# A change to a kernel

A Trainium2 kernel in raw Bass. Each change is traced through the code before it is run; then its result is given, and at the end why.

## The inputs

From the reference program:

~~~python
D_MODEL = 1024
BATCH = 1
SEQ = 256
DEPTH = 1
RET_HEADS = 4
RET_QK_DIM = 64
RET_V_DIM = 128
RET_CHUNK = 128
RET_WIDTH = RET_HEADS * RET_V_DIM
MOBA_HEADS = 8
MOBA_HEAD_DIM = 64
MOBA_WIDTH = MOBA_HEADS * MOBA_HEAD_DIM
MOBA_BLOCK = 256
MOBA_TOPK = 3
MOBA_QBLOCK = 64
REL_BUCKETS = 32
REL_MAX_DIST = 128
D_FF = -(-8 * D_MODEL // (3 * 256)) * 256
MIX_WIDTH = RET_WIDTH + MOBA_WIDTH
IN_COLS = 2 * RET_HEADS * RET_QK_DIM + 2 * RET_WIDTH + 3 * MOBA_WIDTH
EPS = 1e-6
ROPE_BASE = 10000.0
kernel_name = "hybrid_retention_moba_sandwich_block"
_drawn_inputs = setup_inputs
def setup_inputs(seed: int = 0) -> dict:
    key = jax.random.key(seed)
    ks = jax.random.split(key, 12)
    f32 = jnp.float32
    def w(k, shape, fan_in):
        return jax.random.normal(k, shape, f32) * fan_in ** -0.5
    def gain(k):
        return 1.0 + 0.02 * jax.random.normal(k, (DEPTH, D_MODEL), f32)
    return {
        "x": jax.random.normal(ks[0], (BATCH, SEQ, D_MODEL), f32),
        "w_in": w(ks[1], (DEPTH, D_MODEL, IN_COLS), D_MODEL),
        "w_out": w(ks[2], (DEPTH, MIX_WIDTH, D_MODEL), MIX_WIDTH),
        "pre_mix_norm": gain(ks[3]),
        "post_mix_norm": gain(ks[4]),
        "pre_ffn_norm": gain(ks[5]),
        "post_ffn_norm": gain(ks[6]),
        "rel_bias": 0.5 * jax.random.normal(ks[7], (REL_BUCKETS, MOBA_HEADS), f32),
        "w_gate": w(ks[8], (DEPTH, D_MODEL, D_FF), D_MODEL),
        "w_up": w(ks[9], (DEPTH, D_MODEL, D_FF), D_MODEL),
        "w_down": w(ks[10], (DEPTH, D_FF, D_MODEL), D_FF),
    }
def setup_inputs(seed=0):
    import zlib
    import numpy as np
    out = dict(_drawn_inputs(seed))
    spreads = {}
    factors = {'post_mix_norm': 3.484, 'pre_ffn_norm': 3.235, 'post_ffn_norm': 4.753}
    for name, (base, spread) in spreads.items():
        noise = np.random.default_rng([zlib.crc32(name.encode()), seed]).standard_normal(out[name].shape)
        drawn = base * np.exp(spread * noise) if base else spread * noise
        out[name] = __import__('jax').numpy.asarray(drawn.astype(out[name].dtype))
    for name, factor in factors.items():
        out[name] = (out[name] * factor).astype(out[name].dtype)
    return out
~~~

## The kernel

This version passes the check below. Parts that the changes do not touch are left out, as marked.

~~~python
import math
from contextlib import ExitStack
import numpy as np
import concourse.bass as bass
from concourse import mybir
F32 = mybir.dt.float32
F32R = mybir.dt.float32r
BF16 = mybir.dt.bfloat16
ALU = mybir.AluOpType
ACT = mybir.ActivationFunctionType
AX_X = mybir.AxisListType.X
P = 128
D = 1024
S = 256
NT = S // P
NK = D // P
RH, RD, RV = 4, 64, 128
MH, MD = 8, 64
MB = MH * MD // P
IN_COLS = 2 * RH * RD + 2 * RH * RV + 3 * MH * MD
DFF = -(-8 * D // (3 * 256)) * 256
EPS = 1e-6
BUCKETS, MAX_DIST = 32, 128
CW = 512
UNIT = 1024
RQK_COL, RV_COL, RG_COL, MQ_COL, MK_COL, MV_COL = range(6)
ORDER = [MQ_COL, MK_COL, MV_COL, RQK_COL, RV_COL, RG_COL]
NG = IN_COLS // CW
UPG = NK * CW // UNIT
KPU = UNIT // CW
N_IN = NG * UPG
WOUT_K = [4, 5, 6, 7, 0, 1, 2, 3]
N_OUT = len(WOUT_K)
FG = 256
NF = DFF // FG
GU = NK * 2 * FG // UNIT
DN = FG * D // (P * UNIT)
PER = GU + DN
RAW = 6
RING = 8
DRING = 4
HALVED = 4
WARM = 10
LEAD = 4
LO_UNITS = {16: [], 17: [20], 18: [21], 19: [22, 23]}
MASKED = 1e30
REV = 2 * P + S // 2
Q_T, K_T, S0, RQK_T = 6, 9, 10, 18
PT_LAG, PV_LAG = 2, 3
RS_SLOT = {19: [0], 20: [1, 2], 21: [3]}
RS_BANK = [0, 0, 1, 0]
RPV_SLOT = {21: [0, 1], 22: [2, 3]}
MIX_T = 22
def backwards(ap):
    *outer, (step, n) = [list(d) for d in ap.ap]
    return bass.AP(ap.tensor, ap.offset + (n - 1) * step, [*outer, [-step, n]])
def hybrid_layer(nc, xt, x, g_post_mix, g_pre_ffn, g_post_ffn, rel_bias,
                 w_in, w_out, w_gu, w_dn, ident_c, rope_c, decay_c, bucket_c, bias_row, out):
    with ExitStack() as ctx:
        def sb(name, shape, dt=F32, scope=ctx):
            return scope.enter_context(nc.sbuf_tensor(name, shape, dt))
        def sem(name):
            return ctx.enter_context(nc.semaphore(name))
        raw = sb("raw", [P, RAW, UNIT])
        w_hi = sb("w_hi", [P, RING, UNIT], F32R)
        w_lo = sb("w_lo", [P, RING, UNIT], F32R)
        a_hi = sb("a_hi", [P, NK, S], F32R)
        a_lo = sb("a_lo", [P, NK, S], F32R)
        m_hi = sb("m_hi", [P, NK, S], F32R)
        m_lo = sb("m_lo", [P, NK, S], F32R)
        xs = sb("xs", [P, NT, D])
        xg = sb("xg", [P, NT, D])
# ... lines 73 to 84 left out
        RET_ = 4
        FACTORS = [(what, t) for what in (X_, RET_, MIX_, X1_, F_) for t in range(NT)]
        with ExitStack() as attn:
# ... lines 88 to 96 left out
            with ExitStack() as early:
                qn = sb("qn", [P, NT, CW], scope=early)
                kn = sb("kn", [P, NT, CW], scope=early)
                xT = sb("xT", [P, NK + NK * S], scope=early)
                rel = sb("rel", [BUCKETS + 1, MH], scope=early)
                bucket = sb("bucket", [BUCKETS + 1, REV], scope=early)
# ... lines 103 to 127 left out
        bank01 = ctx.enter_context(nc.psum_tensor("bank01", [P, 2, CW], F32))
        bank23 = ctx.enter_context(nc.psum_tensor("bank23", [P, 2, CW], F32))
        bank45 = ctx.enter_context(nc.psum_tensor("bank45", [P, 2, CW], F32))
        bank67 = ctx.enter_context(nc.psum_tensor("bank67", [P, 2, CW], F32))
# ... lines 132 to 137 left out
        def pg(g):
            return bank45 if isinstance(g, int) and g == 1 else bank01
        def pt(g):
            return bank01 if isinstance(g, int) and g == 0 else bank45
        pf = [bank67, bank23]
        raw_half = [sem(f"raw_half{i}") for i in range(HALVED)]
        raw_loaded = [sem(f"raw_loaded{i}") for i in range(RAW)]
        warmed = sem("warmed")
        hi_half = sem("hi_half")
        lo_half = sem("lo_half")
        hi_ready = sem("hi_ready")
        lo_ready = sem("lo_ready")
        w_used = sem("w_used")
        d_used = sem("d_used")
        xt_loaded = [sem(f"xt_loaded{i}") for i in range(NK // KPU)]
        xt_first = sem("xt_first")
        x_loaded = [sem(f"x_loaded{t}") for t in range(NT)]
        gm_loaded = sem("gm_loaded")
        gp_loaded = sem("gp_loaded")
        gf_loaded = sem("gf_loaded")
        ident_loaded = sem("ident_loaded")
        rope_loaded = sem("rope_loaded")
        decay_loaded = sem("decay_loaded")
        rel_loaded = sem("rel_loaded")
        rel_one = sem("rel_one")
        brow_done = sem("brow_done")
        brow_ready = sem("brow_ready")
        brow_stored = sem("brow_stored")
        bias_loaded = sem("bias_loaded")
        x_hi = sem("x_hi")
        x_lo = sem("x_lo")
        sq_done = sem("sq_done")
        stat = sem("stat")
        var_ready = sem("var_ready")
        half_ready = sem("half_ready")
        rstd_ready = sem("rstd_ready")
        nq_ready = sem("nq_ready")
        proj_done = sem("proj_done")
        q_nat = sem("q_nat")
        k_nat = sem("k_nat")
        v_nat = sem("v_nat")
        rv_nat = sem("rv_nat")
        rot_ready = sem("rot_ready")
        gate_ready = sem("gate_ready")
        q_turned = sem("q_turned")
        k_turned = sem("k_turned")
        r_turned = sem("r_turned")
        qT_ready = sem("qT_ready")
        kT_ready = sem("kT_ready")
        kT_odd = sem("kT_odd")
        kz_zeroed = sem("kz_zeroed")
        rqz_zeroed = sem("rqz_zeroed")
        rT_ready = sem("rT_ready")
        s_done = sem("s_done")
        l_ready = sem("l_ready")
        p_ready = sem("p_ready")
        pt_done = sem("pt_done")
        pT_ready = sem("pT_ready")
# ... lines 196 to 225 left out
        def gu_n(g, s):
            return N_IN + N_OUT + GU + PER * (g - 1) + s
        def dn_n(g, j):
            if isinstance(g, int) and g == NF - 1:
                return N_IN + N_OUT + GU + PER * g + j
            return N_IN + N_OUT + GU + PER * g + GU + j
        assert PER == RAW
        def gain(k):
            return xT[:, k:k + 1]
        def x_block(k):
            return xT[:, NK + k * S:NK + (k + 1) * S]
        def wait_x_block(eng, k):
            if k == 0:
                eng.wait_ge(xt_first, 16)
            elif k == 1 or k % KPU == 0:
                eng.wait_ge(xt_loaded[k // KPU], 16)
        def wait_raw(eng, n, rounds=0):
            eng.wait_ge(raw_loaded[n % RAW], 16 * rounds + 16 * (n // RAW + 1))
        def wait_factor(eng, what, t):
            eng.wait_ge(rstd_ready, FACTORS.index((what, t)) + 1)
        def wait_projection(eng, group, t):
            if t == 0:
                eng.wait_ge(proj_done, group + 1)
            else:
                eng.wait_ge(w_used, UPG * (group + 1))
        def wait_mixer(eng, t, c):
            if (t, c) == (1, 1):
                eng.wait_ge(w_used, N_IN + N_OUT)
            else:
                eng.wait_ge(wm_done, 2 * t + c + 1)
        def wait_gate_up(eng, g, t):
            if t == 0:
                eng.wait_ge(gu_done, g + 1)
            else:
                eng.wait_ge(w_used, GU * g + (N_IN + N_OUT + GU))
        def wait_down(eng, g, t):
            if t == 0:
                eng.wait_ge(dn_done, g + 1)
            else:
                eng.wait_ge(d_used, DN * g + DN)
        block = ctx.enter_context(nc.Block())
        @block.sync
        def _(sp):
            def load(n, slot, src):
                if not (isinstance(n, int) and n < RAW):
                    sp.wait_ge(lo_ready, n - RAW + 1)
                sp.dma_start(raw[:, slot, :], src).then_inc(raw_loaded[slot], 16)
            def load_x(k0, k1, done):
                a, b = (NK + k0 * S if k0 else 0), NK + k1 * S
                sp.dma_start(xT[:, a:b], xt[:, a:b]).then_inc(done, 16)
            for n in range(N_IN):
                if 5 <= n < 5 + NT:
                    sp.dma_start(xs[:, n - 5, :], x[(n - 5) * P:(n - 4) * P, :]).then_inc(x_loaded[n - 5], 16)
                if n == 6:
                    sp.dma_start(ident[:, :], ident_c).then_inc(ident_loaded, 16)
                if n < HALVED:
                    for i in range(KPU):
                        sp.dma_start(raw[:, n, i * CW:(i + 1) * CW], w_in[n][:, i * CW:(i + 1) * CW]
                                     ).then_inc(raw_half[n] if i == 0 else raw_loaded[n], 16)
                        if n == 0:
                            load_x(i, i + 1, xt_first if i == 0 else xt_loaded[0])
                        elif i == 0:
                            load_x(KPU * n, KPU * (n + 1), xt_loaded[n])
                elif n < NK // KPU:
                    load_x(KPU * n, KPU * (n + 1), xt_loaded[n])
                    load(n, n % RAW, w_in[n])
                else:
                    load(n, n % RAW, w_in[n])
                if n == 12:
                    sp.dma_start(rope[:, :, :, :], rope_c).then_inc(rope_loaded, 16)
                if n == 15:
                    sp.dma_start(decay[:, :, :], decay_c).then_inc(decay_loaded, 16)
                if n == 16:
                    sp.dma_start(gp[:, :], g_pre_ffn.broadcast_to([P, D])).then_inc(gp_loaded, 16)
                if n == 18:
                    sp.dma_start(gm[:, :], g_post_mix.broadcast_to([P, D])).then_inc(gm_loaded, 16)
            for i in range(N_OUT):
                load(N_IN + i, (N_IN + i) % RAW, w_out[i])
            base = N_IN + N_OUT
            for s in range(GU):
                load(base + s, (base + s) % RAW, w_gu[s])
            def group(g, n0):
                for s in range(GU):
                    load(gu_n(g, s), (n0 + s) % RAW, w_gu[GU * g + s])
                for j in range(DN):
                    load(dn_n(g - 1, j), (n0 + GU + j) % RAW, w_dn[DN * (g - 1) + j])
            group(1, gu_n(1, 0))
            group(2, gu_n(2, 0))
# ... lines 314 to 327 left out
        def _(pool):
            def factor(i):
                what, t = FACTORS[i]
                src = rms4[:, t, :] if what == RET_ else va[:, what, t:t + 1]
                dst = rs4[:, t, :] if what == RET_ else rstd[:, what, t:t + 1]
                pool.wait_ge(var_ready, i + 1)
                pool.tensor_tensor(dst, src, half[:, 0:src.shape[1]], ALU.pow).then_inc(rstd_ready, 1)
# ... lines 335 to 346 left out
            pool.wait_ge(brow_stored, 16)
            pool.wait_ge(x_lo, NK)
            pool.dma_start(bias[:, :, :], bass.AP(bias_row.tensor, 0, [[1, P], [REV, MH], [1, S]])
                           ).then_inc(bias_loaded, 16)
# ... lines 351 to 355 left out
                pool.wait_ge(rqz_zeroed, odd + 1)
            for what in (RET_, MIX_):
                for t in range(NT):
                    factor(FACTORS.index((what, t)))
            for c in range(2):
                cols = slice(c * CW, (c + 1) * CW)
                pool.wait_ge(mixn_ready, c + 1)
                pool.tensor_tensor(xs[:, 0, cols], xs[:, 0, cols], mix[:, 0, cols], ALU.add
                                   ).then_inc(x1_ready[0], 1)
            for t in range(NT):
                factor(FACTORS.index((X1_, t)))
            for t in range(NT):
                factor(FACTORS.index((F_, t)))
        @block.scalar
        def _(act):
            def hi_in(n):
                wait_raw(act, n)
                if n >= RING:
                    act.wait_ge(w_used, n - RING + 1)
                act.activation(w_hi[:, n % RING, :], raw[:, n % RAW, :], ACT.Copy).then_inc(hi_ready, 1)
            squared = [0]
            def squares(what, t, c, src):
                if squared[0]:
                    act.wait_ge(sq_done, squared[0])
                squared[0] += 1
                act.activation(junk[:, 0:CW], src, ACT.Square, scale=1.0 / math.sqrt(D),
                               accum_out=ms[:, what, t, c:c + 1]).then_inc(sq_done, 1)
            act.dma_start(bucket[:, :], bucket_c).then_inc(rel_loaded, 16)
            act.dma_start(rel[0:BUCKETS, :], rel_bias).then_inc(rel_loaded, 16)
            act.wait_ge(half_ready, 1)
            act.activation(warm[:, :], half[:, :], ACT.Copy).then_inc(warmed, 1)
            for i in range(NK // KPU):
                for k in range(KPU * i, KPU * (i + 1)):
                    if i < HALVED:
                        cols = slice(k % KPU * CW, (k % KPU + 1) * CW)
                        if k % KPU == 0:
                            act.wait_ge(raw_half[i], 16)
                        else:
                            wait_raw(act, i)
                        act.activation(w_hi[:, i, cols], raw[:, i, cols], ACT.Copy
                                       ).then_inc(hi_half if k % KPU == 0 else hi_ready, 1)
                    wait_x_block(act, k)
                    act.activation(a_hi[:, k, :], x_block(k), ACT.Copy, scale=gain(k)).then_inc(x_hi, 1)
            def rows_out(dst, group, scale, done):
                for t in range(NT):
                    wait_projection(act, group, t)
                    act.activation(dst[:, t, :], pj[group % 2][:, t, :], ACT.Copy,
                                   scale=scale(t)).then_inc(done, 1)
            def turned_out(dst, src, turned, done, order=lambda ap: ap):
                for t in range(NT):
                    act.wait_ge(turned, t + 1)
                    act.activation(dst[:, :, t * P:(t + 1) * P],
                                   order(src[:, t, :].rearrange("p (b i) -> p b i", i=P)), ACT.Copy
                                   ).then_inc(done, 1)
            def r_x(t):
                return rstd[:, X_, t:t + 1]
            for u in range(N_IN):
                if 0 <= u - (S0 + 1) < MH:
                    h = u - (S0 + 1)
                    act.wait_ge(l_ready, h + 1)
                    for t, (a, b) in enumerate([(0, P), (P, 3 * P)]):
                        act.activation(pr[:, h % 3, a:b], pr[:, h % 3, a:b], ACT.Exp,
                                       bias=lmin[:, t, h:h + 1], scale=-1.0,
                                       accum_out=esum[:, t, h:h + 1]).then_inc(p_ready, 1)
                if u == Q_T + 1:
                    turned_out(qT, wk, q_turned, qT_ready, order=backwards)
                if u == K_T + 1:
                    for t in range(NT):
                        act.wait_ge(k_turned, t + 1)
                        act.activation(kz[0:64, 0:MH:2, t * P:(t + 1) * P],
# ... lines 426 to 478 left out
            def mixer_squares(t, c):
                wait_mixer(act, t, c)
                squares(MIX_, t, c, pm[t][:, c, :])
            def a_hi_part(t, c):
                act.wait_ge(hg_turned, 2 * t + c + 1)
                act.activation(a_hi[:, 4 * c:4 * c + 4, t * P:(t + 1) * P],
                               ph[:, c, :].rearrange("p (b i) -> p b i", i=P), ACT.Copy
                               ).then_inc(ahi_ready, 1)
            def x1_squares(t):
                for c in range(2):
                    act.wait_ge(x1_ready[t], c + 1)
                    squares(X1_, t, c, xs[:, t, c * CW:(c + 1) * CW])
# ... lines 491 to 496 left out
            def hi_gu(g, s, g0):
                n0 = gu_n(g0, s)
                wait_raw(act, n0, g - g0)
                a0 = N_IN + N_OUT + GU * g0 + s
                act.wait_ge(w_used, N_IN + N_OUT + GU * g + s - RING + 1)
                act.activation(w_hi[:, a0 % RING, :], raw[:, n0 % RAW, :], ACT.Copy).then_inc(hi_ready, 1)
            def hi_dn(g, j, g0):
                n0 = dn_n(g0, j)
                wait_raw(act, n0, g - g0)
                if not (isinstance(g, int) and DN * g + j < DRING):
                    act.wait_ge(d_used, DN * g + j - DRING + 1)
                act.activation(d_hi[:, (DN * g0 + j) % DRING, :], raw[:, n0 % RAW, :], ACT.Copy
                               ).then_inc(hi_ready, 1)
            def silu(g, t):
                wait_gate_up(act, g, t)
                if not (isinstance(g, int) and g == 0):
                    act.wait_ge(hid_ready[t], g)
                act.activation(sil[:, t, :], pg(g)[:, t, 0:FG], ACT.Silu, scale=rstd[:, X1_, t:t + 1]
                               ).then_inc(sil_ready[t], 1)
            def h_hi_part(g, t):
                act.wait_ge(h_turned[t], g + 1)
                if not (isinstance(g, int) and g == 0):
                    wait_down(act, g - 1, t)
                act.activation(h_hi[:, t, :, :], pt(g)[:, t, 0:FG].rearrange("p (b i) -> p b i", i=P),
                               ACT.Copy).then_inc(hhi_ready[t], 1)
            def group(g, g0, more=True):
                if g0 > 1:
                    h_hi_part(g - 1, 1)
                ahead = 1 if g0 == 1 else GU - 1
                if more:
                    for s in range(ahead):
# ... lines 528 to 551 left out
            for j in range(DN):
                hi_dn(0, j, 0)
            group(1, 1)
            with act.Fori(2, NF - 2, 2) as g:
                group(g, 2)
                group(g + 1, 3)
            group(NF - 1, NF - 1, more=False)
            h_hi_part(NF - 1, 1)
            for t in range(NT):
                for c in range(2):
                    act.wait_ge(f_done, 2 * t + c + 1)
                    squares(F_, t, c, pf[t][:, c, :])
        @block.vector
        def _(dve):
            steps = [0]
            def small(ins):
                steps[0] += 1
                ins.then_inc(stat, 1)
                dve.wait_ge(stat, steps[0])
            def lo_in(n):
                dve.wait_ge(hi_ready, n + 1)
                dve.tensor_tensor(w_lo[:, n % RING, :], raw[:, n % RAW, :],
                                  w_hi[:, n % RING, :].bitcast(F32), ALU.subtract).then_inc(lo_ready, 1)
            def factor(what, t, squared):
                dve.wait_ge(sq_done, squared)
                dve.tensor_scalar(va[:, what, t:t + 1], ms[:, what, t, 0:1], ms[:, what, t, 1:2], EPS,
                                  ALU.add, ALU.add).then_inc(var_ready, 1)
            for i in range(NK // KPU):
                for k in range(KPU * i, KPU * (i + 1)):
                    if i < HALVED:
                        cols = slice(k % KPU * CW, (k % KPU + 1) * CW)
                        dve.wait_ge(hi_half if k % KPU == 0 else hi_ready, i + 1)
                        dve.tensor_tensor(w_lo[:, i, cols], raw[:, i, cols], w_hi[:, i, cols].bitcast(F32),
                                          ALU.subtract).then_inc(lo_half if k % KPU == 0 else lo_ready, 1)
                    wait_x_block(dve, k)
                    dve.wait_ge(x_hi, k + 1)
                    dve.scalar_tensor_tensor(out=a_lo[:, k, :], in0=x_block(k), scalar=gain(k),
                                             in1=a_hi[:, k, :].bitcast(F32), op0=ALU.mult,
                                             op1=ALU.subtract).then_inc(x_lo, 1)
            def rotary(t):
                half = RD // 2
                r = rstd[:, X_, t:t + 1]
                src = pj[1][:, t, :].rearrange("p (n d) -> p n d", d=half)
                halves = pj[1][:, t, :].rearrange("p (n a d) -> p n a d", a=2, d=half)
                turned = rot_b[:, :].rearrange("p (n a d) -> p n a d", a=2, d=half)
                def table(i, n):
                    return rope[:, t, i:i + 1, :].broadcast_to([P, n, half])
                wait_projection(dve, 3, t)
                dve.scalar_tensor_tensor(out=rot[:, t, :].rearrange("p (n d) -> p n d", d=half), in0=src,
                                         scalar=r, in1=table(0, 4 * RH), op0=ALU.mult, op1=ALU.mult)
                dve.scalar_tensor_tensor(out=turned[:, :, 0, :], in0=halves[:, :, 1, :], scalar=r,
                                         in1=table(2, 2 * RH), op0=ALU.mult, op1=ALU.mult)
                small(dve.scalar_tensor_tensor(out=turned[:, :, 1, :], in0=halves[:, :, 0, :], scalar=r,
                                               in1=table(1, 2 * RH), op0=ALU.mult, op1=ALU.mult))
                dve.tensor_tensor(rot[:, t, :], rot[:, t, :], rot_b[:, :], ALU.add).then_inc(rot_ready, 1)
                dve.wait_ge(rot_ready, t + 1)
            def logits(h):
                dve.wait_ge(s_done, h + 1)
                if h >= 3:
                    dve.wait_ge(pt_done, h - 2)
                for t, (a, b) in enumerate([(0, P), (P, 3 * P)]):
                    ins = dve.tensor_tensor_reduce(out=pr[:, h % 3, a:b], in0=wk[:, 0, a:b],
                                                   in1=bias[:, h, P - t * P:S], scale=1.0,
                                                   scalar=3.0e38, op0=ALU.add, op1=ALU.min,
                                                   accum_out=lmin[:, t, h:h + 1])
                ins.then_inc(l_ready, 1)
            for u in range(N_IN):
# ... lines 619 to 644 left out
                if u == NT:
                    wait_factor(dve, X_, NT - 1)
                    dve.tensor_scalar(nq[:, :], rstd[:, X_, :], -1.0 / math.sqrt(MD), None, ALU.mult
                                      ).then_inc(nq_ready, 1)
                for h in RS_SLOT.get(u - 1, []):
                    if h == 0:
                        dve.wait_ge(decay_loaded, 16)
                    dve.wait_ge(rs_done, h + 1)
                    dve.tensor_tensor(rs[:, h, :], wk[:, RS_BANK[h], 0:3 * P], decay[:, h, :], ALU.mult
                                      ).then_inc(rs_ready, 1)
                if u == S0 + PV_LAG + MH:
# ... lines 656 to 658 left out
                    for t in range(NT):
                        dve.tensor_tensor(mix[:, t, CW:D].rearrange("p (h e) -> p h e", e=MD),
                                          po[:, t, :].rearrange("p (h e) -> p h e", e=MD),
                                          erec[:, t, :].unsqueeze(2).broadcast_to([P, MH, MD]),
                                          ALU.mult).then_inc(mix_ready, 1)
                if u > S0 + PT_LAG + MH:
                    lo_in(u + LEAD)
                if u == MIX_T:
                    dve.wait_ge(gp_loaded, 16)
                    for t in range(NT):
                        dve.wait_ge(x_loaded[t], 16)
                        dve.tensor_tensor(xg[:, t, :], xs[:, t, :], gp[:, :], ALU.mult
                                          ).then_inc(xg_ready, 1)
                if u == MIX_T + 1:
# ... lines 673 to 678 left out
                    for t in range(NT):
                        dve.wait_ge(sq4_done, t + 1)
                        small(dve.tensor_reduce(rms4[:, t, :],
                                                ret[:, t, :].rearrange("p (h e) -> p h e", e=RV),
                                                AX_X, ALU.add))
                        dve.tensor_scalar(rms4[:, t, :], rms4[:, t, :], EPS, None, ALU.add
                                          ).then_inc(var_ready, 1)
                    for t in range(NT):
                        wait_factor(dve, RET_, t)
                        dve.tensor_tensor(ret[:, t, :].rearrange("p (h e) -> p h e", e=RV),
                                          ro[:, t, :].rearrange("p (h e) -> p h e", e=RV),
                                          rs4[:, t, :].unsqueeze(2).broadcast_to([P, RH, RV]),
                                          ALU.mult).then_inc(ret_ready, 1)
            for t in range(NT):
                dve.wait_ge(gate_ready, t + 1)
                dve.wait_ge(ret_ready, t + 1)
                dve.tensor_tensor(mix[:, t, 0:CW], ret[:, t, :], gate[:, t, :], ALU.mult
                                  ).then_inc(mix_ready, 1)
            for n in range(N_IN + LEAD, N_IN + N_OUT):
                lo_in(n)
            dve.wait_ge(gm_loaded, 16)
            dve.wait_ge(xg_ready, NT)
            dve.tensor_tensor(gp[:, :], gm[:, :], gp[:, :], ALU.mult).then_inc(xg_ready, 1)
            for t, b in ((0, 1), (1, 0)):
                dve.wait_ge(mhi_ready, NT + t + 1)
# ... lines 704 to 709 left out
            def scaled(t):
                if t == 0:
                    dve.wait_ge(xg_ready, NT + 1)
                for c in range(2):
                    cols = slice(c * CW, (c + 1) * CW)
                    if c == 0:
                        dve.wait_ge(sq_done, 5 + 2 * t)
                    else:
                        if t == 1:
                            a_lo_part(0, 0)
                        factor(MIX_, t, 6 + 2 * t)
                        if t == 1:
                            a_lo_part(0, 1)
                    dve.tensor_tensor(mix[:, t, cols], pm[t][:, c, :], gp[:, cols], ALU.mult
                                      ).then_inc(mixg_ready, 1)
                wait_factor(dve, MIX_, t)
                dve.wait_ge(mixg_ready, 2 * t + 2)
                for c in range(2):
                    cols = slice(c * CW, (c + 1) * CW)
                    dve.scalar_tensor_tensor(out=xg[:, t, cols], in0=mix[:, t, cols],
                                             scalar=rstd[:, MIX_, t:t + 1], in1=xg[:, t, cols],
                                             op0=ALU.mult, op1=ALU.add).then_inc(hg_ready, 1)
            def a_lo_part(t, c):
                dve.wait_ge(ahi_ready, 2 * t + c + 1)
                dve.tensor_tensor(a_lo[:, 4 * c:4 * c + 4, t * P:(t + 1) * P],
                                  ph[:, c, :].rearrange("p (b i) -> p b i", i=P),
                                  a_hi[:, 4 * c:4 * c + 4, t * P:(t + 1) * P].bitcast(F32), ALU.subtract
                                  ).then_inc(alo_ready, 1)
            def residual(t):
                for c in range(2):
                    cols = slice(c * CW, (c + 1) * CW)
                    dve.scalar_tensor_tensor(out=mix[:, t, cols], in0=pm[t][:, c, :],
                                             scalar=rstd[:, MIX_, t:t + 1], in1=gm[:, cols],
                                             op0=ALU.mult, op1=ALU.mult).then_inc(mixn_ready, 1)
            dve.wait_ge(gm_loaded, 16)
            scaled(0)
            scaled(1)
            def lo_gu(g, s, g0):
                n0 = gu_n(g0, s)
                slot = (N_IN + N_OUT + GU * g0 + s) % RING
                dve.wait_ge(hi_ready, gu_n(g, s) + 1)
                dve.tensor_tensor(w_lo[:, slot, :], raw[:, n0 % RAW, :], w_hi[:, slot, :].bitcast(F32),
                                  ALU.subtract).then_inc(lo_ready, 1)
            def lo_dn(g, j, g0):
                n0 = dn_n(g0, j)
                slot = (DN * g0 + j) % DRING
                dve.wait_ge(hi_ready, dn_n(g, j) + 1)
                dve.tensor_tensor(d_lo[:, slot, :], raw[:, n0 % RAW, :], d_hi[:, slot, :].bitcast(F32),
                                  ALU.subtract).then_inc(lo_ready, 1)
            def hidden(g, t):
                dve.wait_ge(sil_ready[t], g + 1)
                if not (isinstance(g, int) and g == 0):
                    dve.wait_ge(h_turned[t], g)
                dve.scalar_tensor_tensor(out=hid[:, t, :], in0=pg(g)[:, t, FG:2 * FG],
                                         scalar=rstd[:, X1_, t:t + 1], in1=sil[:, t, :],
                                         op0=ALU.mult, op1=ALU.mult).then_inc(hid_ready[t], 1)
            def h_lo_part(g, t):
                dve.wait_ge(hhi_ready[t], g + 1)
                dve.tensor_tensor(h_lo[:, t, :, :], pt(g)[:, t, 0:FG].rearrange("p (b i) -> p b i", i=P),
                                  h_hi[:, t, :, :].bitcast(F32), ALU.subtract).then_inc(hlo_ready[t], 1)
            def group(g, g0, more=True):
                if g0 > 1:
                    h_lo_part(g - 1, 1)
                ahead = 1 if g0 == 1 else GU - 1
                if more:
                    for s in range(ahead):
# ... lines 776 to 812 left out
            for t in range(NT):
                for c in range(2):
                    cols = slice(c * CW, (c + 1) * CW)
                    if c == 0:
                        dve.wait_ge(sq_done, 13 + 2 * t)
                    else:
                        factor(F_, t, 14 + 2 * t)
                    dve.tensor_tensor(res[:, t, cols], pf[t][:, c, :], gf[:, cols], ALU.mult
                                      ).then_inc(res_part, 1)
                wait_factor(dve, F_, t)
                dve.wait_ge(res_part, 2 * t + 2)
                for c in range(2):
                    cols = slice(c * CW, (c + 1) * CW)
                    dve.scalar_tensor_tensor(out=res[:, t, cols], in0=res[:, t, cols],
                                             scalar=rstd[:, F_, t:t + 1], in1=xs[:, t, cols],
                                             op0=ALU.mult, op1=ALU.add).then_inc(res_ready, 1)
        @block.tensor
        def _(pe):
            def product(acc, hi, lo, wh, wl, first, last):
                pe.matmul(acc, hi, wh, start=first, stop=False)
                pe.matmul(acc, hi, wl, start=False, stop=False)
                return pe.matmul(acc, lo, wh, start=False, stop=last)
            def tile(t):
                return slice(t * P, (t + 1) * P)
            def turn(dst, src, blocks, done):
                for b in range(blocks):
                    ins = pe.transpose(dst[:, b * P:(b + 1) * P], src[:, b * P:(b + 1) * P], ident[:, :])
                ins.then_inc(done, 1)
            ones = nc.const_aps.tensor(1.0, (P, CW), BF16)
            for _ in range(WARM):
                pe.matmul(bank67[:, 0, :], ones[:, 0:P], ones, start=True, stop=True)
            def bias_row_product():
                pe.wait_ge(rel_one, 1)
                pe.wait_ge(rel_loaded, 32)
                pe.matmul(wk[0:MH, 0, 0:REV], rel[:, :], bucket[:, :], start=True, stop=True
                          ).then_inc(brow_done, 1)
            def first_unit(u):
                for i in range(KPU):
                    k, cols = KPU * u + i, slice(i * CW, (i + 1) * CW)
                    pe.wait_ge(hi_half if i == 0 else hi_ready, u + 1)
                    pe.wait_ge(x_hi, k + 1)
                    for t in range(NT):
                        pe.matmul(pj[0][:, t, :], a_hi[:, k, tile(t)], w_hi[:, u, cols],
                                  start=(k == 0), stop=False)
                    pe.wait_ge(lo_half if i == 0 else lo_ready, u + 1)
                    for t in range(NT):
                        pe.matmul(pj[0][:, t, :], a_hi[:, k, tile(t)], w_lo[:, u, cols],
                                  start=False, stop=False)
                    pe.wait_ge(x_lo, k + 1)
                    for t in range(NT):
                        ins = pe.matmul(pj[0][:, t, :], a_lo[:, k, tile(t)], w_hi[:, u, cols],
                                        start=False, stop=(k == NK - 1))
                        if t == 0 and k == NK - 1:
                            ins.then_inc(proj_done, 1)
                    if k == 0:
                        bias_row_product()
                ins.then_inc(w_used, 1)
            for u in range(N_IN):
                g, s = divmod(u, UPG)
                if u < HALVED:
                    first_unit(u)
                else:
                    pe.wait_ge(lo_ready, u + 1)
                for t in range(0 if u < HALVED else NT):
                    if s == 0:
                        if g == 2:
                            pe.wait_ge(q_nat, t + 1)
                        if g == 3:
# ... lines 881 to 885 left out
                    for i in range(KPU):
                        k = KPU * s + i
                        if g == 0 and t == 0:
                            pe.wait_ge(x_lo, k + 1)
                        ins = product(pj[g % 2][:, t, :], a_hi[:, k, tile(t)], a_lo[:, k, tile(t)],
                                      w_hi[:, u % RING, i * CW:(i + 1) * CW],
                                      w_lo[:, u % RING, i * CW:(i + 1) * CW],
                                      first=(k == 0), last=(k == NK - 1))
                    if s == UPG - 1 and t == 0:
                        ins.then_inc(proj_done, 1)
                if u >= HALVED:
# ... lines 897 to 908 left out
                if 0 <= u - S0 < MH:
                    h = u - S0
                    b = h // 2
                    if h == 0:
                        pe.wait_ge(kz_zeroed, 2)
                        pe.wait_ge(kT_ready, NT)
                        pe.wait_ge(kT_odd, NT)
                    else:
                        pe.wait_ge(l_ready, h)
                    pe.matmul(wk[:, 0, 0:P], qT[:, b, tile(0)], kz[:, h, tile(0)], start=True, stop=True)
# ... lines 919 to 940 left out
                for h in RS_SLOT.get(u, []):
# ... lines 942 to 946 left out
                    elif h == 2:
                        pe.wait_ge(pT_ready, MH)
                    else:
                        pe.wait_ge(rs_ready, 1 if h == 1 else 2)
                    pe.matmul(wk[:, RS_BANK[h], 0:2 * P], rk[:, b, tile(0)], rqz[:, h, :],
                              start=True, stop=True)
# ... lines 953 to 963 left out
                if u == MIX_T:
                    for t, b in ((0, 1), (1, 0)):
                        pe.wait_ge(mix_ready, t + 1)
                        pe.wait_ge(rs_ready, 3 if b else 4)
                        turn(wk[:, b, :], mix[:, t, CW:D], 4, mix_turned)
            def mixer(t, part, c, between=None):
                for i in range(4 * part, 4 * part + 4):
                    k, n = WOUT_K[i], N_IN + i
                    if t == 0:
                        pe.wait_ge(lo_ready, n + 1)
                    ins = product(pm[t][:, c, :], m_hi[:, k, tile(t)], m_lo[:, k, tile(t)],
                                  w_hi[:, n % RING, c * CW:(c + 1) * CW],
                                  w_lo[:, n % RING, c * CW:(c + 1) * CW],
                                  first=(i == 0), last=(i == N_OUT - 1))
                    if t == 1 and c == 1:
                        ins.then_inc(w_used, 1)
                    if between and i == 4 * part + 1:
                        between()
                return ins
# ... lines 983 to 995 left out
            def turn_scaled(t, c):
                pe.wait_ge(hg_ready, 2 * t + c + 1)
                if t == 1:
                    pe.wait_ge(alo_ready, c + 1)
                turn(ph[:, c, :], xg[:, t, c * CW:(c + 1) * CW], 4, hg_turned)
            mixer(1, 1, 0).then_inc(wm_done, 1)
            mixer(1, 1, 1, between=lambda: turn_scaled(0, 0))
            turn_scaled(0, 1)
            def gate_up(g, t, g0, hook=None):
                if not (isinstance(g, int) and g <= 1):
                    pe.wait_ge(hid_ready[t], g)
                for s in range(GU):
                    a0 = N_IN + N_OUT + GU * g0 + s
                    if t == 0:
                        pe.wait_ge(lo_ready, (gu_n(g, s) if g0 else N_IN + N_OUT + s) + 1)
                    for i in range(KPU):
                        k = KPU * s + i
                        if g0 == 0 and k % 4 == 0:
                            pe.wait_ge(alo_ready, 2 * t + k // 4 + 1)
                        ins = product(pg(g)[:, t, :], a_hi[:, k, tile(t)], a_lo[:, k, tile(t)],
                                      w_hi[:, a0 % RING, i * CW:(i + 1) * CW],
                                      w_lo[:, a0 % RING, i * CW:(i + 1) * CW],
                                      first=(k == 0), last=(k == NK - 1))
                    if t == 1:
                        ins.then_inc(w_used, 1)
# ... lines 1021 to 1024 left out
            def turn_hidden(g, t):
                pe.wait_ge(hid_ready[t], g + 1)
                if not (isinstance(g, int) and g == 0):
                    pe.wait_ge(hlo_ready[t], g)
                turn(pt(g)[:, t, :], hid[:, t, :], DN, h_turned[t])
            def down(g, t, g0, last=False):
# ... lines 1031 to 1033 left out
                for c in range(2):
                    for j in range(DN):
                        slot = (DN * g0 + j) % DRING
                        if t == 0 and c == 0:
                            pe.wait_ge(lo_ready, dn_n(g, j) + 1)
                        ins = product(pf[t][:, c, :], h_hi[:, t, j, :], h_lo[:, t, j, :],
                                      d_hi[:, slot, c * CW:(c + 1) * CW],
                                      d_lo[:, slot, c * CW:(c + 1) * CW],
                                      first=(g0 == 0 and j == 0), last=(last and j == DN - 1))
                        if t == 1 and c == 1 and not last:
                            ins.then_inc(d_used, 1)
                    if last:
                        ins.then_inc(f_done, 1)
                if t == 0 and not last:
                    ins.then_inc(dn_done, 1)
            def first_hidden(s):
                if s == 1:
                    for t in range(NT):
                        turn_hidden(0, t)
            def group(g, g0):
                for t in range(NT):
                    gate_up(g, t, g0, hook=first_hidden if g0 == 1 and t == 1 else None)
                down(g - 1, 0, g0 - 1)
                for t in range(NT):
                    turn_hidden(g, t)
                down(g - 1, 1, g0 - 1)
            def scaled_hook(s):
                if s >= 2:
                    turn_scaled(1, s - 2)
# ... lines 1063 to 1071 left out
def _bucket(n):
    exact = BUCKETS // 2
    far = exact + (np.log(np.maximum(n, 1).astype(np.float32) / np.float32(exact))
                   / np.float32(math.log(MAX_DIST / exact)) * np.float32(BUCKETS - exact)).astype(np.int32)
    return np.where(n < exact, n, np.minimum(far, BUCKETS - 1))
def _constants():
    ident = np.eye(P, dtype=np.float32)
    half = RD // 2
    inv = np.float32(10000.0) ** (-np.arange(half, dtype=np.float32) / np.float32(half))
    ang = (np.arange(S, dtype=np.float32)[:, None] * inv[None, :]).astype(np.float32).astype(np.float64)
    rope = np.stack([np.cos(ang), np.sin(ang), -np.sin(ang)], 1).astype(np.float32)
    rope = np.ascontiguousarray(rope.reshape(NT, P, 3, half).transpose(1, 0, 2, 3))
    log_gamma = np.log1p(-np.exp(np.linspace(math.log(1.0 / 32), math.log(1.0 / 512), RH)))
    j = np.arange(P)[:, None]
    dist = np.concatenate([np.arange(S)[None, :] - j, np.arange(P)[None, :] - j], 1)
    decay = np.where(dist >= 0, np.exp(np.maximum(dist, 0)[None] * log_gamma[:, None, None]), 0.0) * RD ** -0.5
    decay = np.ascontiguousarray(decay.transpose(1, 0, 2)).astype(np.float32)
    n = S - 1 - np.arange(REV)
# ... lines 1090 to 1094 left out
def _laid_out(i):
    def a(name):
        return np.asarray(i[name])
# ... lines 1098 to 1101 left out
    return {
        "xt": np.concatenate([a("pre_mix_norm")[0].reshape(NK, P).T,
                              x.T.reshape(NK, P, S).transpose(1, 0, 2).reshape(P, NK * S)], 1),
        "x": x,
        "g_post_mix": a("post_mix_norm"),
# ... lines 1107 to 1109 left out
        "w_in": w_in.transpose(3, 0, 2, 1, 4).reshape(N_IN, P, UNIT),
        "w_out": a("w_out")[0].reshape(NK, P, D)[WOUT_K],
        "w_gu": np.stack([gate, up], 4).transpose(3, 0, 2, 1, 4, 5).reshape(NF * GU, P, UNIT),
        "w_dn": a("w_down")[0].reshape(NF * DN, P, D),
    }
def kernel(**inputs):
    import concourse.bacc as bacc
    from concourse.bass_utils import run_bass_kernel_spmd
    arrays = {k: np.ascontiguousarray(v) for k, v in {**_laid_out(inputs), **_constants()}.items()}
    nc = bacc.Bacc("TRN2", target_bir_lowering=False, num_devices=1)
    args = {k: nc.dram_tensor(f"in_{k}", v.shape, mybir.dt.from_np(v.dtype), kind="ExternalInput").ap()
            for k, v in arrays.items()}
    args["bias_row"] = nc.dram_tensor("bias_row", (MH, REV), F32, kind="Internal").ap()
    args["out"] = nc.dram_tensor("out", (S, D), F32, kind="ExternalOutput").ap()
    hybrid_layer(nc, **args)
    r = run_bass_kernel_spmd(nc, [{f"in_{k}": v for k, v in arrays.items()}], core_ids=[0])
    return r.results[0]["out"].reshape(1, S, D)
~~~

## The check

Each version is built for the chip and then run in the instruction-level simulator with its race detector on. The run must end, and the outputs must be finite and agree with the reference within bounds. A version can fail by a data race, a semaphore race, a deadlock, NaN or inf, wrong values, a read of memory that it has not written, or a refusal by the build. The simulator fills memory that was never written with NaN and refuses most reads of bytes that still belong to an earlier tile. The race detector takes semaphore waits and drains, with what follows from them, as order. Queue order serves between TensorE's matmuls and transposes, except in the row-tile case below; on another engine it does not order a compute instruction's write after an earlier compute instruction's read, whatever the distance. It also counts as data races, when nothing orders them, two engines on one PSUM bank and 32-partition quadrant, reads included; two matmuls from different row tiles of one tiling mode into one bank and quadrant; and two Pool instructions in which different Q7 cores both read or both write the same 16 partitions, the cores being counted from each operand's start partition. A wait on an engine's compute instruction covers its earlier compute instructions. Most reads of SBUF or PSUM bytes last written under another tensor's name are refused, padding included.

## Change 1, to the kernel above

~~~diff
--- before.py
+++ after.py
@@ -40,7 +40,7 @@
 RING = 8
 DRING = 4
 HALVED = 4
-WARM = 10
+WARM = 9
 LEAD = 4
 LO_UNITS = {16: [], 17: [20], 18: [21], 19: [22, 23]}
 MASKED = 1e30
@@ -165,6 +165,7 @@
         brow_stored = sem("brow_stored")
         bias_loaded = sem("bias_loaded")
         x_hi = sem("x_hi")
+        x_first = sem("x_first")
         x_lo = sem("x_lo")
         sq_done = sem("sq_done")
         stat = sem("stat")
@@ -282,8 +283,8 @@
                     for i in range(KPU):
                         sp.dma_start(raw[:, n, i * CW:(i + 1) * CW], w_in[n][:, i * CW:(i + 1) * CW]
                                      ).then_inc(raw_half[n] if i == 0 else raw_loaded[n], 16)
-                        if n == 0:
-                            load_x(i, i + 1, xt_first if i == 0 else xt_loaded[0])
+                        if n == 0 and i == 1:
+                            load_x(1, 2, xt_loaded[0])
                         elif i == 0:
                             load_x(KPU * n, KPU * (n + 1), xt_loaded[n])
                 elif n < NK // KPU:
@@ -380,6 +381,7 @@
                 squared[0] += 1
                 act.activation(junk[:, 0:CW], src, ACT.Square, scale=1.0 / math.sqrt(D),
                                accum_out=ms[:, what, t, c:c + 1]).then_inc(sq_done, 1)
+            act.dma_start(xT[:, 0:NK + S], xt[:, 0:NK + S]).then_inc(xt_first, 16)
             act.dma_start(bucket[:, :], bucket_c).then_inc(rel_loaded, 16)
             act.dma_start(rel[0:BUCKETS, :], rel_bias).then_inc(rel_loaded, 16)
             act.wait_ge(half_ready, 1)
@@ -394,6 +396,8 @@
                             wait_raw(act, i)
                         act.activation(w_hi[:, i, cols], raw[:, i, cols], ACT.Copy
                                        ).then_inc(hi_half if k % KPU == 0 else hi_ready, 1)
+                    if k == 0:
+                        continue
                     wait_x_block(act, k)
                     act.activation(a_hi[:, k, :], x_block(k), ACT.Copy, scale=gain(k)).then_inc(x_hi, 1)
             def rows_out(dst, group, scale, done):
@@ -576,6 +580,8 @@
                 dve.wait_ge(sq_done, squared)
                 dve.tensor_scalar(va[:, what, t:t + 1], ms[:, what, t, 0:1], ms[:, what, t, 1:2], EPS,
                                   ALU.add, ALU.add).then_inc(var_ready, 1)
+            wait_x_block(dve, 0)
+            dve.tensor_scalar(a_hi[:, 0, :], x_block(0), gain(0), None, ALU.mult).then_inc(x_first, 1)
             for i in range(NK // KPU):
                 for k in range(KPU * i, KPU * (i + 1)):
                     if i < HALVED:
@@ -583,8 +589,11 @@
                         dve.wait_ge(hi_half if k % KPU == 0 else hi_ready, i + 1)
                         dve.tensor_tensor(w_lo[:, i, cols], raw[:, i, cols], w_hi[:, i, cols].bitcast(F32),
                                           ALU.subtract).then_inc(lo_half if k % KPU == 0 else lo_ready, 1)
-                    wait_x_block(dve, k)
-                    dve.wait_ge(x_hi, k + 1)
+                    if k == 0:
+                        dve.wait_ge(x_first, 1)
+                    else:
+                        wait_x_block(dve, k)
+                        dve.wait_ge(x_hi, k)
                     dve.scalar_tensor_tensor(out=a_lo[:, k, :], in0=x_block(k), scalar=gain(k),
                                              in1=a_hi[:, k, :].bitcast(F32), op0=ALU.mult,
                                              op1=ALU.subtract).then_inc(x_lo, 1)
@@ -850,7 +859,10 @@
                 for i in range(KPU):
                     k, cols = KPU * u + i, slice(i * CW, (i + 1) * CW)
                     pe.wait_ge(hi_half if i == 0 else hi_ready, u + 1)
-                    pe.wait_ge(x_hi, k + 1)
+                    if k == 0:
+                        pe.wait_ge(x_first, 1)
+                    else:
+                        pe.wait_ge(x_hi, k)
                     for t in range(NT):
                         pe.matmul(pj[0][:, t, :], a_hi[:, k, tile(t)], w_hi[:, u, cols],
                                   start=(k == 0), stop=False)
~~~

### Trace

1. The hunks in order.
 - `WARM` goes from 10 to 9: one warm-up matmul fewer into `bank67[:, 0, :]`.
 - A new semaphore `x_first`.
 - SP load loop: the first branch becomes `if n == 0 and i == 1`, issuing `load_x(1, 2, xt_loaded[0])`; the `elif i == 0` line stays. Buffer `xT`, semaphore `xt_loaded[0]`.
 - ACT: a new DMA of `xT[:, 0:NK + S]`, incrementing `xt_first`.
 - ACT loop: `continue` at k = 0, skipping `wait_x_block(act, 0)` and the activation into `a_hi[:, 0, :]`.
 - DVE: waits for block 0, then `tensor_scalar` writes `a_hi[:, 0, :]`, incrementing `x_first`.
 - DVE loop: k = 0 waits on `x_first`, other k on `x_hi >= k`.
 - PE `first_unit`: the same substitution.

2. Warm-up. Each of the WARM matmuls has `start=True, stop=True` and its result is not accumulated. With 9 rather than 10, the data read later from `bank67` as `pf[0]` is unaffected, since `pf[0]` starts with `first=(g0 == 0 and j == 0)`. This alters timing only.

3. Counting `x_hi`. ACT now increments for k = 1..7, so it ends at 7. After k = 1 the value is 1, after k = 4 it is 4, after k = 7 it is 7. DVE and PE wait for `x_hi >= k`: 1, 4 and 7 respectively. Each is met exactly by the activation of that k. `HALVED` is 4 and NK // KPU = 4, so `first_unit` covers all eight blocks and the ordinary `product` path at g = 0 is never reached. The renumbering agrees.

4. Block 0 on DVE. `a_hi[:, 0, :]` is F32R in SBUF, and the operation is `x_block(0)` times a [P, 1] scalar from SBUF. DVE may read both and already writes F32R tiles (`w_lo`, `a_lo`). The following `scalar_tensor_tensor` reads `a_hi[:, 0, :]` back on the same engine; the Trainium skill's Vector engine page states that the pipeline drain does not make a same-engine read-after-write safe. The line `dve.wait_ge(x_first, 1)` stands before that read. PE also waits on `x_first` before its first matmul. This pair is closed.

5. Possible deadlock. DVE's new first instruction waits for `xt_first >= 16`. That increment comes from an ACT DMA placed before any ACT wait, so it is issued at once. PE waits for DVE, and DVE's k = 0 `w_lo` waits for `hi_half` from ACT, which depends on `raw_half[0]` only. No cycle appears.

6. SP loop for n = 0, run by hand. KPU = UNIT // CW = 2, so i is 0 and 1.
 - i = 0: the raw half load, then `n == 0 and i == 1` is False. Control falls to `elif i == 0`, which is True. It issues `load_x(KPU * 0, KPU * 1, xt_loaded[0])`, that is `load_x(0, 2, xt_loaded[0])`.
 - In `load_x`, k0 = 0 gives a = 0, and b = NK + 2 * S = 8 + 512 = 520. So this DMA writes `xT[:, 0:520]`.
 - i = 1: the first branch is True and issues `load_x(1, 2, xt_loaded[0])`, with a = 8 + 256 = 264 and b = 520. It writes `xT[:, 264:520]`.
 Before the change the branch was `if n == 0`, which took both trips and kept n = 0 away from the `elif`.
 For n = 1: i = 0 issues `load_x(2, 4, xt_loaded[1])` once, writing columns 520:1032. For n = 3: `load_x(6, 8, xt_loaded[3])`, columns 1544:2056. Those trips are unchanged.

7. Overlap with the ACT DMA. Does another DMA write columns 0:264? ACT issues `act.dma_start(xT[:, 0:NK + S], ...)`, which is columns 0:264. SP's i = 0 load covers 0:520. Both write 0:264 of every partition. SP's block begins with loads that have no wait (n < RAW skips the `lo_ready` wait, and the halved loads do not wait at all), and ACT's DMA has no wait in front of it. The issuing engines differ, and the Trainium skill's DMA page says that nothing orders DMAs except waiting on a completion semaphore. Two writes to the same SBUF bytes are unordered.

8. Overlap between the two SP DMAs. Columns 264:520 are written at i = 0 and again at i = 1. No wait on `xt_loaded[0]` lies between them on SP. The same DMA page states that two DMAs through the same engine are not ordered in completion. This is a second unordered write-write pair. The values written are identical, so the final numbers would agree, but the accesses are still unordered.

9. The semaphore `xt_loaded[0]`. It now receives 16 + 16 = 32. `wait_x_block` at k = 1 waits for 16. No wait lies between the two DMAs on SP. So ACT and DVE at k = 1 wait on a count that both DMAs feed. This may also be a semaphore race.

10. Readers against the extra DMA. DVE waits for `xt_first` at k = 0 and reads `xT[:, 8:264]` and gain column 0. SP's i = 0 load also writes those columns, and DVE has not waited for `xt_loaded[0]` then. That is a read against an unordered write.

11. Gains on ACT. With `continue` at k = 0, ACT no longer waits on `xt_first`. At k = 1 it waits on `xt_loaded[0]` only, and reads `gain(1)` = `xT[:, 1:2]`, which its own DMA writes. For k = 2..7 it waits on `xt_loaded[k // 2]` at even k, never on `xt_first`. The other ACT waits before it are `half_ready`, `raw_half` and `raw_loaded`. Whoever raises `half_ready` is in left-out lines; the printed DVE prologue does not, and no printed line ties it to `xt_first`. The ACT DMA being on ACT's own queue gives no completion order either. So the gain read is unordered with that write too.

12. Weighing. The overlapping DMA writes into `xT` (steps 7 and 8) exist on every schedule and come at the very start, before any engine reads a block. The unordered readers (steps 10 and 11) follow. The wait on `xt_loaded[0]` (step 9) is a possible rival for the first report, but it is met at a k = 1 wait, after the conflicting writes have been issued. Values would probably be right in a benign run, so wrong values or NaN rank lower. The forecast is a data race on `xT`, with the semaphore race as the alternative.

Verdict before the run: it fails with a data race (chance of passing: 2 in 100).

### Result

The version failed with a data race.

~~~text
RaceCondition: Single-core race (core 0)
WRITE(xT) without proper synchronization with prior op WRITE(xT) that updates xt_first to 16, but this WRITE only waited on xt_first >= 0. Both are SDMA packets (numbered per (queue, engine) ring, over the whole run, in the order their producers registered them): prior is packets on HWDGE queue of Activation (qActDynamicHW) engines 0,1,2,3,4,5,6,7,8,9,10,11,12,13,14,15 (#0 on engine 0); current is packets on HWDGE queue of SP (qSPDynamicHW) engines 0,1,2,3,4,5,6,7,8,9,10,11,12,13,14,15 (#1 on engine 0): different DMA queues, and nothing but a waited semaphore orders packets across queues. Reme [cut]
Prior Instruction I-355 : ACT DMACopy out=[dt.float32@xT_set:[[2056, 128], [1, 264]]] in=[dt.float32@in_xt_set:[[2056, 128], [1, 264]]] queue=qActDynamicHW mode=Copy oob_is_err=True cce_op=AluOpType.bypass single_packet=False ant_dge_precooked=True  update:S[xt_first]+=16
Current Instruction I-53 :  SP DMACopy out=[dt.float32@xT_set:[[2056, 128], [1, 520]]] in=[dt.float32@in_xt_set:[[2056, 128], [1, 520]]] queue=qSPDynamicHW mode=Copy oob_is_err=True cce_op=AluOpType.bypass single_packet=False ant_dge_precooked=True  update:S[xt_loaded0]+=16
~~~

## Trying a fix

Step 7 found this fault, through step 6's fall-through: prior I-355 is ACT's 264-column load raising `xt_first`; current I-53 is SP's 520-column load raising `xt_loaded0`. Guarding `elif` also removes steps 8 to 10; step 11's gain read needs ACT's own `xt_first` wait.

~~~diff
--- before.py
+++ after.py
@@ -286,5 +286,5 @@
                         if n == 0 and i == 1:
                             load_x(1, 2, xt_loaded[0])
-                        elif i == 0:
+                        elif n > 0 and i == 0:
                             load_x(KPU * n, KPU * (n + 1), xt_loaded[n])
                 elif n < NK // KPU:
@@ -397,7 +397,7 @@
                         act.activation(w_hi[:, i, cols], raw[:, i, cols], ACT.Copy
                                        ).then_inc(hi_half if k % KPU == 0 else hi_ready, 1)
+                    wait_x_block(act, k)
                     if k == 0:
                         continue
-                    wait_x_block(act, k)
                     act.activation(a_hi[:, k, :], x_block(k), ACT.Copy, scale=gain(k)).then_inc(x_hi, 1)
             def rows_out(dst, group, scale, done):
~~~

ACT alone now writes columns 0:264 and SP alone 264:520, so `xt_loaded[0]` ends at 16. ACT waits for `xt_first` before reading any gain, and its DMA is issued earlier on the same queue, so no cycle arises. The main remaining risk is a left-out wait that still expects `x_hi` to reach 8; it stops at 7. A second, smaller risk is the DVE write of `a_hi[:, 0, :]`. A pass is likely. Chance of passing: 88 in 100.

The patched version passed the check.

The run confirms that the patched version finishes without a reported race; it was not run on a chip. It also removes the fear of a left-out wait for `x_hi` at 8. The patch cures the fault and keeps the change, except that ACT again waits for `xt_first` at k = 0, a wait that the change had dropped. The moved wait was not tested alone, so its need, which rests partly on left-out lines, is unproven. Another place for it is a wait for `xt_first` at k = 1.

## Why change 1 failed

The rule comes from the message ("nothing but a waited semaphore orders packets across queues"). Before the change `if n == 0:` took both trips and so kept the `elif` shut, and SP alone wrote these columns.

The reported pair writes identical bytes. The same extra load lets two DMAs in flight feed `xt_loaded[0]`.

The trace in hindsight. The forecast was right, and steps 6 and 7 decided it. Recounting finds an overstatement in step 5: `hi_half` does not depend on `raw_half[0]` only, because ACT first passes `act.wait_ge(half_ready, 1)`, raised in left-out lines. The patched version keeps that order and ran to its end, so step 5's conclusion of no deadlock stands. In step 4, PE's "first matmul" can only mean the first that reads `a_hi`: the `WARM` matmuls come ahead of that wait. The message confirms step 7 and, by the 520 columns and `xt_loaded0` of I-53, step 6's trip at i = 0. Steps 8 and 10, from the same extra load, follow from the printed code but were not reported; the patched version has neither of them, since the load is gone. Step 11, the gain read with no `xt_first` wait on ACT, is a separate point that was not reported either; it rests partly on the left-out line that raises `half_ready`. The patched version closes it by moving `wait_x_block(act, k)` ahead of `continue`.

To carry over. When a condition in an `if`/`elif` chain is narrowed, run the trips it no longer takes through the branches below it and write out the ranges they touch. When a DMA moves to another queue, check that the old issuer no longer writes those bytes, or that a waited semaphore orders the two writes, and that an engine which drops its own use of a load still waits for any other data of that load that it reads.
